# A change to a kernel

A Trainium2 kernel in Tile. Each change is traced through the code before it is run; then its result is given, and at the end why.

## The inputs

From the reference program:

~~~python
D_MODEL = 1024
BATCH = 1
SEQ = 1024
DEPTH = 2
N_MIXERS = 2
N_A = (DEPTH + 1) // 2
N_B = DEPTH // 2
N_META = 16
EXPAND = 2
E_CONV = EXPAND * D_MODEL
CONV_WIDTH = 3
E_MLSTM = EXPAND * D_MODEL
N_HEADS = 4
DV = E_MLSTM // N_HEADS
DK = DV // 2
QK = N_HEADS * DK
CHUNK = 64
RMS_EPS = 1e-6
kernel_name = "hybrid_shortconv_mlstm_interleaved"
_drawn_inputs = setup_inputs
def setup_inputs(seed: int = 0) -> dict:
    key = jax.random.key(seed)
    ks = jax.random.split(key, 12)
    f32 = jnp.float32
    x = jax.random.normal(ks[0], (BATCH, SEQ, D_MODEL), f32)
    meta_tokens = jax.random.normal(ks[1], (N_META, D_MODEL), f32)
    norm_w = 1.0 + 0.05 * jax.random.normal(ks[2], (DEPTH, D_MODEL), f32)
    conv_in_w = jax.random.normal(ks[3], (N_A, D_MODEL, 4 * E_CONV), f32) * D_MODEL ** -0.5
    conv_w = jax.random.normal(ks[4], (N_A, CONV_WIDTH, E_CONV), f32) * CONV_WIDTH ** -0.5
    conv_out_w = jax.random.normal(ks[5], (N_A, E_CONV, D_MODEL), f32) * E_CONV ** -0.5
    n_in = 2 * QK + 3 * E_MLSTM + 2 * N_HEADS
    mlstm_in_w = jax.random.normal(ks[6], (N_B, D_MODEL, n_in), f32) * D_MODEL ** -0.5
    i_bias = 0.1 * jax.random.normal(ks[7], (N_B, N_HEADS), f32)
    f_bias = jnp.linspace(3.0, 6.0, N_HEADS, dtype=f32)[None, :] + 0.1 * jax.random.normal(ks[8], (N_B, N_HEADS), f32)
    mlstm_gate_b = jnp.concatenate([i_bias, f_bias], axis=-1)
    mlstm_head_norm_w = 1.0 + 0.05 * jax.random.normal(ks[9], (N_B, E_MLSTM), f32)
    mlstm_out_w = jax.random.normal(ks[10], (N_B, E_MLSTM, D_MODEL), f32) * E_MLSTM ** -0.5
    final_norm_w = 1.0 + 0.05 * jax.random.normal(ks[11], (D_MODEL,), f32)
    return {"x": x, "meta_tokens": meta_tokens, "norm_w": norm_w, "conv_in_w": conv_in_w,
            "conv_w": conv_w, "conv_out_w": conv_out_w, "mlstm_in_w": mlstm_in_w,
            "mlstm_gate_b": mlstm_gate_b, "mlstm_head_norm_w": mlstm_head_norm_w,
            "mlstm_out_w": mlstm_out_w, "final_norm_w": final_norm_w}
def setup_inputs(seed=0):
    import zlib
    import numpy as np
    out = dict(_drawn_inputs(seed))
    spreads = {}
    factors = {'mlstm_head_norm_w': 4.128}
    for name, (base, spread) in spreads.items():
        noise = np.random.default_rng([zlib.crc32(name.encode()), seed]).standard_normal(out[name].shape)
        drawn = base * np.exp(spread * noise) if base else spread * noise
        out[name] = __import__('jax').numpy.asarray(drawn.astype(out[name].dtype))
    for name, factor in factors.items():
        out[name] = (out[name] * factor).astype(out[name].dtype)
    return out
~~~

## The kernel

This version passes the check below. Parts that the changes do not touch are left out, as marked.

~~~python
from contextlib import ExitStack
from copy import copy
from functools import partial
import concourse.bass as bass
import concourse.tile as tile
from concourse import bass_isa, mybir
from concourse._compat import with_exitstack
F32 = mybir.dt.float32
F16 = mybir.dt.float16
I32 = mybir.dt.int32
AF = mybir.ActivationFunctionType
ALU = mybir.AluOpType
AX = mybir.AxisListType
PSUM = bass.MemoryType.PSUM
DRAM = bass.MemoryType.DRAM
P = 128
# ... lines 17 to 25 left out
DV = 512
NC = 4
CHUNK = SEQ // NC
EPS = 1e-6
HALF = 512
RISE = 18
SPLIT0 = ((slice(0, 264), slice(264, 528)), (slice(528, 784), slice(784, 1040)))
SPLIT1 = tuple(tuple(slice(NMETA + p * 512 + i * 256, NMETA + p * 512 + (i + 1) * 256) for i in range(2)) for p in range(2))
WT = 12
UT = 7
QKV_SCALE = 2.0 ** -16
TINY = 2.0 ** -100
OPS = ("P1", "P2", "P6", "P5", "P7", "P3", "P4")
PASSES = ((0, 0), (0, 1), (1, 0))
def pair(t, *idx):
    return tuple(x[idx] for x in t)
@with_exitstack
def trunk(ctx, tc, hx, wci, wco, wqk, wv, woz, wg, wmo, cw, nw, gb, hnw, fnw, out):
    nc = tc.nc
    const = ctx.enter_context(tc.tile_pool(name="const", bufs=1))
    small = ctx.enter_context(tc.tile_pool(name="small", bufs=4))
    wraw = ctx.enter_context(tc.tile_pool(name="wraw", bufs=3))
    wsum = ctx.enter_context(tc.tile_pool(name="wsum", bufs=2))
    whl = ctx.enter_context(tc.tile_pool(name="whl", bufs=5))
    big = ctx.enter_context(tc.tile_pool(name="big", bufs=1))
    bounce = ctx.enter_context(tc.tile_pool(name="bounce", bufs=4, space=DRAM))
    spreading = {}
    class Largest:
        def __init__(self, mx, name, k=1, by_dram=False):
            if mx.shape[1] > k:
                m1 = small.tile([P, 2], F32, tag="m1", name=f"m0_{name}")[:, :k]
                nc.vector.tensor_reduce(out=m1, in_=mx.rearrange("p (k n) -> p k n", k=k), axis=AX.X, op=ALU.max)
                mx = m1
            self.name, self.all = name, []
            for i in range(k):
                if "psum" in spreading and not by_dram:
                    t = spreading["psum"](f"all_{name}_{i}")[:, :P]
                    nc.tensor.matmul(t, mx[:, i : i + 1].broadcast_to([P, P]), ident, start=True, stop=True)
                else:
                    row = bounce.tile([1, P], F32, tag="row", name=f"row_{name}_{i}")
                    nc.sync.dma_start(row.rearrange("o (p n) -> (o p) n", n=1), mx[:, i : i + 1])
                    t = spreading["pool"].tile([P, P], F32, tag="all", name=f"all_{name}_{i}")
                    nc.sync.dma_start(t, row.partition_broadcast(P))
                self.all.append(t)
        def get(self):
            m1 = small.tile([P, 2], F32, tag="m1", name=f"m1_{self.name}")[:, : len(self.all)]
            for i, t in enumerate(self.all):
                nc.vector.tensor_reduce(out=m1[:, i : i + 1], in_=t, axis=AX.X, op=ALU.max)
            return m1
    def exponent(mx, name):
        m1 = (mx if isinstance(mx, Largest) else Largest(mx, name)).get()
        nc.vector.tensor_scalar(out=m1, in0=m1, scalar1=TINY, scalar2=None, op0=ALU.max)
        e = small.tile([P, 1], I32, tag="e", name=f"e_{name}")
        nc.vector.tensor_scalar(out=e, in0=m1.bitcast(I32), scalar1=0x7F800000, scalar2=None, op0=ALU.bitwise_and)
        return e
    def block_scale(mx, t, name):
        e = exponent(mx, name)
        s = small.tile([P, 1], F32, tag="s", name=f"s_{name}", bufs=8)
        inv = small.tile([P, 1], F32, tag="inv", name=f"inv_{name}", bufs=8)
        nc.vector.tensor_scalar(out=s.bitcast(I32), in0=e, scalar1=-1.0, scalar2=float((254 + t) << 23), op0=ALU.mult, op1=ALU.add)
        nc.vector.tensor_scalar(out=inv.bitcast(I32), in0=e, scalar1=float(t << 23), scalar2=None, op0=ALU.subtract)
        return s, inv
    def times(a, b, name, tag="ds"):
        t = small.tile([P, 1], F32, tag=tag, name=name, bufs=8)
        nc.vector.tensor_scalar(out=t, in0=a, scalar1=b, scalar2=None, op0=ALU.mult)
        return t
    def absmax(out_, in_, axis=AX.X):
        nc.vector.tensor_reduce(out=out_, in_=in_, axis=axis, op=ALU.max, apply_absolute_value=True)
    def split(dst, raw, s, eng=None, only=("hi", "lo")):
        hi, lo = dst
        if "hi" in only:
            if s is None:
                nc.scalar.copy(hi, raw)
            else:
                nc.scalar.activation(hi, raw, AF.Identity, scale=s)
        if "lo" in only:
            if s is None:
                (eng or nc.vector).tensor_tensor(out=lo, in0=raw, in1=hi, op=ALU.subtract)
            else:
                nc.vector.scalar_tensor_tensor(out=lo, in0=raw, scalar=s, in1=hi, op0=ALU.mult, op1=ALU.subtract)
# ... lines 106 to 117 stand in the diff
        def load(self, which=(0, 1)):
            self.r = self.r or [None, None]
            for i in which:
                r = self.raws[i] if self.raws else wraw.tile([P, 2, 512], F32, tag="raw", name=f"r{i}_{self.name}")
                nc.sync.dma_start(r, self.src[:, 2 * i : 2 * i + 2])
                self.r[i] = r
        def largest(self, which=(0, 1)):
# ... lines 125 to 131 stand in the diff
            if len(self.seen) == self.mx.shape[1]:
                if self.by_call:
                    self.m0 = small.tile([P, 1], F32, tag="m0", name=f"m0_{self.name}", bufs=2)
                    nc.vector.tensor_reduce(out=self.m0, in_=self.mx, axis=AX.X, op=ALU.max)
                else:
                    self.top = Largest(self.mx, self.name, by_dram=self.raws is not None)
        def spread(self):
            self.top = Largest(self.m0, self.name)
        def largest_in(self, *quarters):
            if self.mx is None:
                self.mx = small.tile([P, 4], F32, tag="mx4", name=f"mx_{self.name}", bufs=1)
            for i in quarters:
                absmax(self.mx[:, i : i + 1], self.r[i // 2][:, i % 2, :])
            self.found(quarters)
        def scales(self):
            self.s, self.inv = block_scale(self.top, WT, self.name)
            if self.layer is not None:
                self.ds = times(self.inv, inv_u[self.layer], f"ds_{self.name}")
        def sum(self, i):
            (a11, a12), (a21, a22) = ([r[:, x, :] for x in range(2)] for r in self.r)
            if i % 2 == 0:
                self.sums.append(wsum.tile([P, 2, 512], F32, tag="sum", name=f"s{i}_{self.name}"))
            t = self.sums[i // 2]
            s1, s2 = self.sums[0][:, 1, :], self.sums[0][:, 0, :]
# ... lines 156 to 161 stand in the diff
            elif step == "b":
                self.put(self.sums[0], ("P6", "P5"), step, only)
            elif step == "c":
                self.put(self.sums[1], ("P7", "P3"), step, only)
            elif self.a21:
                self.put(self.r[1], ("A21", "P4"), step, only)
            else:
                self.put(self.r[1][:, 1:2, :], ("P4",), step, only)
        def stages(self):
            if self.plain:
                if self.r is None:
                    self.load()
                yield
                if self.mx is None:
                    self.largest()
                yield
# ... lines 178 to 184 stand in the diff
            if self.r is None:
                self.load()
            if self.mx is None:
                self.largest()
            self.scales()
            if not self.sums:
                for i in range(4):
                    self.sum(i)
            yield
            for step in "abcd":
                self.operands(step)
                yield
    class GateUnit:
        def __init__(self, src, name):
            self.src, self.name, self.left = src, name, 2
        def stages(self):
            raw = wraw.tile([P, 2, 512], F32, tag="raw", name=f"raw_{self.name}")[:, 0, :]
            nc.sync.dma_start(raw, self.src)
            mx = small.tile([P, 2], F32, tag="mx", name=f"mx_{self.name}")[:, 0:1]
            absmax(mx, raw)
            top = Largest(mx, self.name)
            yield
            self.s, self.inv = block_scale(top, WT, self.name)
            self.w = whl.tile([P, 2, 512], F16, tag="whi", name=f"whl_{self.name}").rearrange("p a (k c) -> p (a k) c", c=128)
            split((self.w[:, :, 0:64], self.w[:, :, 64:128]), raw.rearrange("p (k c) -> p k c", c=64), self.s)
            yield
    units = {}
    order = []
    def announce(key, unit, by_steps=True):
        units[key] = unit
        if by_steps:
            order.append(unit)
        else:
            unit.left = 0
    def all_stages():
        for u in order:
            for _ in u.stages():
                u.left -= 1
                yield
    prep = all_stages()
    def step():
        next(prep, None)
    def ready(key):
        u = units[key]
        while u.left:
            step()
        return u
    def take(key):
        ready(key)
        return units.pop(key)
    class Operands:
        def __init__(self, groups, spare=None, s=None, t1=0):
            self.first = t1
            self.q = [list(q) + [None] for q, _ in groups]
            for q, t in zip(self.q, spare or [q[3] for q in self.q]):
                q[4] = t
            self.dst = [d for _, d in groups]
            self.s = s
        def hi(self, x, i, gs=None):
            for g in gs or range(len(self.q)):
                o, q = self.dst[g][x][0], self.q[g][i]
                if self.s is None:
                    nc.scalar.copy(o, q)
                else:
                    nc.scalar.activation(o, q, AF.Identity, scale=self.s)
        def lo(self, x, i, gs=None, eng=None):
            for g in gs or range(len(self.q)):
                (o_hi, o), q = self.dst[g][x], self.q[g][i]
                if self.s is None:
                    (eng or nc.vector).tensor_tensor(out=o, in0=q, in1=o_hi, op=ALU.subtract)
                else:
                    nc.vector.scalar_tensor_tensor(out=o, in0=q, scalar=self.s, in1=o_hi, op0=ALU.mult, op1=ALU.subtract)
        def put(self, x, i):
            for g in range(len(self.q)):
                self.hi(x, i, (g,))
                self.lo(x, i, (g,))
        def sub(self, o, a, b, eng, gs=None):
            for g in gs or range(len(self.q)):
                q = self.q[g]
                (eng or nc.vector).tensor_tensor(out=q[o], in0=q[a], in1=q[b], op=ALU.subtract)
        def t1(self, eng=None, gs=None):
            self.sub(self.first, 1, 0, eng, gs)
        def t2(self, eng=None):
            self.sub(4, 3, self.first, eng)
        def t3(self, eng=None):
            self.sub(1, 3, 1, eng)
        def t4(self, eng=None):
# ... lines 272 to 301 left out
    for j in range(NJ):
        announce(f"xc{j}", Unit(wci[2 * j], f"xc{j}", a21=j == 0, layer=0, plain=j == 0))
        announce(f"zb{j}", Unit(wci[2 * j + 1], f"zb{j}", a21=j == 0, layer=0, plain=j == 0))
        G = j // 4 - 1
        if j % 4 == 0 and j > 0 and G < 2 or j == NJ - 1:
            for g in (2, 3) if j == NJ - 1 else (G,):
                for i in range(2):
                    announce(f"co{g}_{i}", Unit(wco[g, i], f"co{g}_{i}"), (g, i) != (NG - 1, 1))
    for hd in range(NH + 1):
        if hd == 0:
            announce("g", GateUnit(wg, "g"))
        if hd < NH:
            for which in (1, 0) if hd == 0 else (0, 1):
                announce(f"{'qk'[which]}{hd}", Unit(wqk[which, hd], f"{'qk'[which]}{hd}", which == 1), hd > 0)
# ... lines 316 to 318 left out
        if hd < NH:
            for i in range(2):
                announce(f"v{hd}_{i}", Unit(wv[hd, i], f"v{hd}_{i}", True), hd > 0 or i > 0)
            for which in range(2):
                for i in range(2):
                    announce(f"{'oz'[which]}{hd}_{i}", Unit(woz[which, hd, i], f"{'oz'[which]}{hd}_{i}", layer=1))
# ... lines 325 to 334 left out
    ident16 = const.tile([P, P], F16, name="ident16")
# ... lines 336 to 342 left out
    spreading["pool"] = l0.enter_context(tc.tile_pool(name="largest", bufs=3, side="right", reuse_waits="tile"))
    nws, inv_u, s_u = [], [], []
    with tc.tile_pool(name="rise", bufs=1, space=PSUM) as p:
        spreading["psum"] = lambda name: p.tile([P, 512], F32, name=name)
        rise = p.tile([P, P], F32, name="rise")
        for _ in range(RISE // 2):
            nc.tensor.matmul(rise, ones, ones, start=True, stop=True)
        for i in range(2):
            mx = small.tile([P, 1], F32, tag="mx", name=f"mx_nw{i}")
            absmax(mx, nw_sb[:, i, :])
            s, inv = block_scale(mx, UT, f"nw{i}")
# ... lines 354 to 362 left out
        for _ in range(RISE - RISE // 2):
            nc.tensor.matmul(rise, ones, ones, start=True, stop=True)
        del spreading["psum"]
    class Rstd:
        def __init__(self, tmp, acc, n, blocks, name, sums=None):
            self.tmp, self.acc, self.n, self.blocks, self.name = tmp, acc, n, blocks, name
            self.sums = acc[:, 1024 - blocks :] if sums is None else sums[:, :blocks]
            self.opened, self.r, self.banks = False, None, set()
        def add(self, term, blocks, last):
            for i, b in enumerate(blocks):
                mm(self.sums[: self.n, b : b + 1], term[:, i * self.n : (i + 1) * self.n], ones[:, :1], not self.opened, last)
                self.opened = True
        def root(self, blocks=None):
# ... lines 376 to 379 left out
            nc.scalar.activation(r, self.sums[: self.n, b], AF.Sqrt, scale=1.0 / D, bias=eps[: self.n])
# ... lines 381 to 391 left out
        def beside(self, acc):
            other = copy(self)
            other.acc, other.banks = acc, set()
# ... lines 395 to 400 left out
    class Normed:
        def __init__(self, pool, i, cols, name, spare=None):
            self.i, self.cols = i, cols
            n = cols[0].stop - cols[0].start
            self.rooms = tiles = [pool.tile([P, 2, 2, 2, n], F32, name=f"u32_{name}_{r}") for r in range(2)]
# ... lines 406 to 421 left out
    class Squares:
        def __init__(self, pool, w, name):
            self.pool, self.w, self.name = pool, w, name
            self.room = pool.tile([P, 2, 2, w], F32, name=f"ssq_{name}")
            self.sums, self.terms = [None, None], [[], []]
            self.quarters, self.squares = [], []
        def square(self):
            nh, hv = self.quarters.pop(0)
            if self.sums[nh] is not None:
                sq = self.pool.tile([P, 2, self.w], F32, tag="sq", name=f"sq_{self.name}", bufs=3)
                self.squares.append((nh, sq))
            else:
                self.sums[nh] = sq = self.room[:, nh]
                self.terms[nh].append(sq)
            nc.scalar.activation(sq, hv, AF.Square)
        def add(self, eng):
            nh, sq = self.squares.pop(0)
            o = self.sums[nh]
            eng.tensor_tensor(out=o, in0=o, in1=sq, op=ALU.add)
# ... lines 441 to 445 left out
    def pool(stack, name, **kw):
        return stack.enter_context(tc.tile_pool(name=name, reuse_waits="tile", **{"bufs": 1, **kw}))
# ... lines 448 to 452 left out
    with l0:
# ... lines 454 to 468 left out
        uo0 = [[tuple(p.tile([P, 2, TH], F16, name=f"u0_{r}_{x}_{i}") for x in ("hi", "lo")) for i in range(len(OPS))] for r, p in enumerate((kept_pool, ub_b))]
# ... lines 470 to 480 left out
        with ExitStack() as n0:
            nt = pool(n0, "nt0")
            b12 = tuple(nt.tile([P, 4, TH], F16, name=f"b12_{x}") for x in ("hi", "lo"))
# ... lines 484 to 504 left out
            def product(acc, a, b, fresh):
                feed(
                    spans(acc), lambda kt: pair(unit.ops[a], slice(None), slice(kt * P, (kt + 1) * P)),
                    lambda kt, c: pair(u.dst[kt // 2][b], slice(None), kt % 2, c), 4, fresh,
                )
            with by_hand(mybir.EngineType.PE):
# ... lines 511 to 522 left out
                zb, following = units["zb0"], units["xc1"]
                zb.by_call = following.by_call = True
                zb.load((0,))
# ... lines 526 to 553 left out
                zb.load((1,))
# ... lines 555 to 569 left out
                zb.largest((0,))
# ... lines 571 to 576 left out
                zb.largest((1,))
# ... lines 578 to 585 left out
                zb.spread()
# ... lines 587 to 615 left out
                following.largest((0,))
# ... lines 617 to 620 left out
                following.largest((1,))
# ... lines 622 to 643 left out
        gt = tuple(tmp.tile([P, 7, 2, TH], F16, name=f"g_{x}") for x in ("hi", "lo"))
        def project(name, on11, on12, on21, on22):
            unit = take(name)
            ops = unit.ops
# ... lines 648 to 650 left out
            def run(x, acc, fresh):
                i = OPS.index(x)
                feed(spans(acc), lambda kt: pair(ops[x], slice(None), slice(kt * P, (kt + 1) * P)), lambda kt, c: pair(uo0[kt // 2][i], slice(None), kt % 2, c), 4, fresh)
# ... lines 654 to 676 left out
        def conv_tile(j, g, between):
            xt = row_tile("xz", f"x_{j}")
            c2 = []
            project(
                f"xc{j}",
# ... lines 682 to 690 left out
            if j == NJ - 1:
                for un in range(2):
                    units[f"co3_{un}"].largest()
# ... lines 694 to 706 left out
            project(
                f"zb{j}",
# ... lines 709 to 713 left out
        class Lane:
            def __init__(self, ops, new, pieces, quarter):
                self.ops, self.new, self.pieces, self.quarter = ops, new, pieces, quarter
        def add_product(name, groups, inv_g, copies, hook=None, direct_in=None, order=None):
            by_products = isinstance(inv_g, dict)
            taken = {}
            for un, gi in order or [(un, gi) for un in range(2) for gi in range(len(groups))]:
                lanes = groups[gi]
                if un not in taken:
                    unit = units.pop(f"{name}_{un}") if by_products else take(f"{name}_{un}")
                    taken[un] = unit.ops, None if by_products else times(unit.inv, inv_g, f"ds_{name}_{un}")
# ... lines 725 to 727 left out
                ops, ds = taken[un]
                if by_products:
                    ds = inv_g[un, gi]
                def run(op, lanes, accs, fresh):
                    for lane, acc in zip(lanes, accs):
                        for pieces in lane.pieces(acc):
                            for n in range(6):
                                (q, kt), passes = ((n // 2, n % 2), ((0, 0), (1, 0), (0, 1))) if by_products else ((n % 3, n // 3), PASSES)
                                a, b = passes[q]
                                for o, m, cols, opens in pieces:
                                    mm(
                                        o, ops[op][a][:, kt * 256 + m * P : kt * 256 + (m + 1) * P], lane.ops[op][b][:, kt, cols],
# ... lines 740 to 784 left out
        def whole_lane(ops, m):
            return Lane(
                ops, lambda name: used(acc_tile(name)),
# ... lines 788 to 790 left out
        def part_lane(ops, split):
            n = split[0].stop - split[0].start
            return Lane(
                ops, lambda name: acc_tile(name)[:, :, :n],
# ... lines 795 to 805 left out
        def conv_out(G, inv_g, hook=None):
            add_product(f"co{G}", [[whole_lane(ops_in(gt), m) for m in range(2)]], inv_g, copy_two, hook)
        def group_ops(G, g32, mxg):
            s, inv = block_scale(mxg, WT, f"g{G}")
            if G == 3:
                flat = g32.rearrange("p e a n -> p e (a n)")
                for cs, ops in zip(SPLIT0, part_ops):
                    moving_ops([([flat[:, 2 * kh : 2 * kh + 2, c] for kh in range(2) for c in cs], ops)], s, nc.gpsimd)
# ... lines 814 to 821 left out
        for j in range(NJ):
# ... lines 823 to 826 left out
            if j == NJ - 1:
                early = pool(ahead, "ahead", side="right")
                for un in range(2):
                    unit = units[f"co3_{un}"]
                    unit.raws = [early.tile([P, 2, 512], F32, name=f"early_{un}_{i}") for i in range(2)]
# ... lines 832 to 838 left out
            absmax(m_new[:, jj : jj + 1], g_new[:, jj].rearrange("p a n -> p (a n)"))
# ... lines 840 to 856 left out
        uo = tuple(ub.tile([P, 7, 4, HALF], F16, name=f"u1_{x}") for x in ("hi", "lo"))
        um = ub.tile([P, KT, 48], F16, name="um")
# ... lines 859 to 862 left out
        free = [t for ops in uo0[0] for t in ops]
        def kept_tile(dtype=F16, n=TOK):
            t = free.pop().rearrange("p a n -> p (a n)")
            return (t.bitcast(F32) if dtype == F32 else t)[:, :n]
        kt_ = tuple([kept_tile() for _ in range(2)] for _ in range(2))
        qt = tuple([kept_tile(n=SEQ) for _ in range(2)] for _ in range(2))
# ... lines 869 to 871 left out
        def kept_at(which, mh, nh):
            t, off = {"k": (kt_, NMETA), "q": (qt, 0)}[which]
            return tuple(x[mh][:, off + nh * HALF : off + (nh + 1) * HALF] for x in t)
# ... lines 875 to 882 left out
        def plain(ops, mh, kt, sl=slice(0, P)):
            x = (("P1", "P2"), ("A21", "P4"))[mh][kt // 4]
            o = (kt % 4) * P
            return pair(ops[x], slice(None), slice(o + sl.start, o + sl.stop))
        def meta_products(ops, pm, opened=False):
            for mh in range(2):
                for kt in range(KT):
                    w = plain(ops, mh, kt)
# ... lines 891 to 893 left out
        def meta_keys(pm, name):
# ... lines 895 to 898 left out
            for mh in range(2):
                keep(tuple(x[mh][:, :NMETA] for x in kt_), k32[:, mh])
# ... lines 901 to 909 left out
        def decays(hd, room):
            dec = room[:, : SEQ - CHUNK].rearrange("p (c n) -> p c n", c=NC - 1)
            nc.sync.dma_start(room[:, : SEQ - CHUNK], i_d[hd : hd + 1, NMETA + CHUNK :].partition_broadcast(P))
            return dec
        def room(x):
            t = uo[0][:, OPS.index(x)]
            return t[:, 0:2], t[:, 2:4]
        units["co3_1"].rooms = {"a": room("P7"), "b": room("P4"), "c": room("P3"), "d": room("P6")}
# ... lines 918 to 936 left out
        u32 = Normed(nt, 1, halves, "b", [x.room.rearrange("p a b n -> p (a b n)")[:, : 2 * HALF].rearrange("p (a n) -> p a n", a=2) for x in sqs])
# ... lines 938 to 943 left out
        for unit in (k_unit, q_unit, v_unit):
            unit.by_call = True
# ... lines 946 to 948 left out
        rstds, rs, at = [None, None], [None, None], [None, None]
        def square(part):
            sqs[part].square()
        def add(part, eng):
            sqs[part].add(eng)
# ... lines 954 to 981 left out
        plan = {
            (0, 0, "P2"): [(square, 0), (k_unit.largest, (0,))],
            (0, 0, "P6"): [(table,)],
            (0, 0, "P5"): [(k_unit.largest, (1,))],
# ... lines 986 to 995 left out
            (0, 1, "P2"): [(k_unit.operands, "a"), (q_unit.load, (1,)), (square, 1), (u32.gain, 2, second), (q_unit.largest, (0,)), (k_sum, 2)],
            (0, 1, "P6"): [(rooted, 0), (k_sum, 3)],
            (0, 1, "P5"): [(spread, 0), (copied, 0), (scale, 0, 0, first), (scale, 2, 0, first, pool_)],
            (0, 1, "P7"): [(u.hi, "P1", 0, first), (scale, 0, 0, second), (scale, 2, 0, second, pool_), (q_unit.largest, (1,))],
# ... lines 1000 to 1013 left out
        with by_hand(mybir.EngineType.PE):
# ... lines 1015 to 1030 left out
            def run(which, x, i, fresh=False):
                ops = unit_of[which].ops[x]
                feed(
                    [(acc[which][:, i], slice(None))], lambda kt: pair(ops, slice(None), slice(kt * P, (kt + 1) * P)),
                    lambda kt, c: pair(u_ops[x], slice(None), kt, c), 4, fresh,
                )
            def copy_acc(which, i, t):
                nc.scalar.activation(t, acc[which][:, i], AF.Identity, scale=qkv)
            def axpy(which, i, t):
                nc.vector.scalar_tensor_tensor(out=t, in0=acc[which][:, i], scalar=qkv, in1=t, op0=ALU.mult, op1=ALU.add)
            more = rs[0][:, :HALF]
            of = {("k", 0, 0): w_tiles[0], ("q", 0, 0): w_tiles[1], ("k", 1, 1): w_tiles[2], ("q", 1, 1): more, ("k", 0, 1): w_tiles[0], ("q", 0, 1): w_tiles[1]}
            def kept(which, mh, nh):
                v = of[which, mh, nh]
                keep(kept_at(which, mh, nh), v)
                if which == "q":
                    for c, run in ((1, slice(CHUNK, HALF)),) if nh == 0 else ((2, slice(0, CHUNK)), (3, slice(CHUNK, HALF))):
                        nc.scalar.copy(qd[c][:, mh], v[:, run])
            rooms = [[cpp.tile([P, 528], F32, tag="cp", name=f"c_{x}{i}").bitcast(F16)[:, :1024].rearrange("p (a n) -> p a n", a=2) for i in range(2)] for x in "kq"]
            k_unit.rooms["c"], q_unit.rooms["c"] = rooms
# ... lines 1051 to 1098 left out
            sq_rooms = [nt.tile([P, 2, 264], F32, tag="sq", name=f"d_{i}", bufs=3).rearrange("p a n -> p (a n)").bitcast(F16) for i in range(3)]
            k_unit.rooms["d"] = [t[:, :1024].rearrange("p (a n) -> p a n", a=2) for t in sq_rooms[:2]]
            q_unit.rooms["d"] = [sq_rooms[2][:, i * 512 : (i + 1) * 512].rearrange("p (a n) -> p a n", a=1) for i in range(2)]
            v_unit.load()
            run("k", "P3", 1)
            rows = [t.rearrange("p a b c n -> p (a b c n)") for t in u32.rooms]
            left = [t[:, 3 * TOK :] for t in rows]
            rows = [t[:, i * TOK : (i + 1) * TOK] for t in rows for i in range(3)]
            gate, real = sqs[0].room.rearrange("p a b n -> p (a b n)")[: 32 + NH, :TOK], slice(NMETA, TOK)
# ... lines 1108 to 1116 left out
            nc.scalar.activation(ga, gf, AF.Abs)
            k_unit.operands("d")
            q_unit.operands("d")
            v_unit.largest()
# ... lines 1121 to 1165 left out
            meta_products(k_unit.ops, km, True)
# ... lines 1167 to 1201 left out
    def project(name, sc, on11, on12, on21, on22, fresh_tile=w_tile, tokens_out=False, extra=None, during=None):
        unit = take(name)
        ops, s = unit.ops, unit.s
# ... lines 1205 to 1207 left out
        def run(x, acc, fresh):
            if not tokens_out:
                feed([(acc, slice(None))], lambda kt: pair(ops[x], slice(None), slice(kt * P, (kt + 1) * P)), lambda kt, c: pair(u_ops[x], slice(None), kt, c), 4, fresh)
                return
            for kt in range(4):
                for q, (a, b) in enumerate(PASSES):
                    for t in range(4):
                        mm(
                            acc[:, t * P : (t + 1) * P], u_ops[x][b][:, kt, t * P : (t + 1) * P], ops[x][a][:, kt * P : (kt + 1) * P],
# ... lines 1217 to 1248 left out
        if extra:
            extra(ops)
# ... lines 1251 to 1253 left out
    v_m, kw_m, p_m = (spots[0].bitcast(F16)[:NR, i : i + n] for i, n in ((0, DV), (DV, 256), (DV + 256, CHUNK)))
    one_m = one.tile([NR, 1], F16, name="one_m")
# ... lines 1256 to 1259 left out
    ones16 = one.tile([P, 1], F16, name="ones16")
    nc.vector.memset(ones16, 1.0)
    def q_or_k(hd, which, ip=None):
        if which == 0:
            dec = decays(hd, ip.tile([P, SEQ - CHUNK], F32, name=f"dec{hd}"))
        def at(mh, nh):
            return kept_at("qk"[which], mh, nh)
        def kept(mh, nh):
            def f(v):
                keep(at(mh, nh), v)
                if which == 0:
# ... lines 1271 to 1273 left out
        def kept_acc(acc, ds):
            keep_acc(at(1, 0), acc)
            if which == 0:
                nc.vector.scalar_tensor_tensor(out=qd[1][:, 1], in0=acc[:, CHUNK:], scalar=QKV_SCALE, in1=dec[:, 0], op0=ALU.mult, op1=ALU.mult)
        def meta_k(ops):
            pm = s_tile(f"km{hd}")[:, :96]
            meta_products(ops, pm)
            meta_keys(pm, f"k32_{hd}")
        return project(
            f"{'qk'[which]}{hd}",
# ... lines 1284 to 1288 left out
            extra=meta_k if which else None,
        )
    def score_units(hd, s_q, s_k):
        mx = small.tile([P, 2, 2], F32, tag="mxqk", name=f"mxqk{hd}", bufs=1)
        for i, t in enumerate((qt, kt_)):
            for mh in range(2):
                absmax(mx[:, i, mh : mh + 1], t[0][mh])
        mq = Largest(mx.rearrange("p a b -> p (a b)"), f"qk{hd}", 2).get()
# ... lines 1297 to 1319 left out
    def values(hd, at, during):
        v = tuple(at.tile([P, 8, DV], F16, name=f"v{x}_{hd}") for x in ("hi", "lo"))
        kv = small.tile([P, 2], F32, tag="kv", name=f"kv{hd}", bufs=2)
        for un in range(2):
# ... lines 1324 to 1327 left out
            def meta_v(ops):
                pm = s_tile(f"vm{hd}_{un}")
                meta_products(ops, pm[:, :96])
                sums = pm[:, :96].rearrange("p (m n) -> p m n", m=2)
                v32 = small.tile([P, 2, NMETA], F32, tag="k32", name=f"v32_{hd}_{un}", bufs=2)
                nc.scalar.activation(v32, sums[:, :, 32:48], AF.Identity, scale=qkv)
                nc.vector.scalar_tensor_tensor(out=v32, in0=sums[:, :, 0:NMETA], scalar=qkv, in1=v32, op0=ALU.mult, op1=ALU.add)
# ... lines 1335 to 1359 left out
    class Attention:
# ... lines 1361 to 1367 left out
        def weighted_keys(self):
# ... lines 1369 to 1373 left out
            for c in range(NC - 1):
                ps = s_tile(f"kw{hd}_{c}")
                room = n32[0][:, 0] if c == 0 else n32[1][:, 1 + c]
                t = tuple(room.bitcast(F16).rearrange("p (x b n) -> p x b n", x=2, b=2)[:, x] for x in range(2))
# ... lines 1378 to 1387 left out
        def decayed_queries(self, c):
            t = tuple(self.at.tile([P, 2, CHUNK], F16, tag=f"qd{x}", name=f"qd{x}{self.hd}_{c}", bufs=2) for x in ("hi", "lo"))
            split(t, qd[c], self.c_q)
            self.qdc[c] = t
        def weights(self, c):
# ... lines 1393 to 1412 left out
            p = tuple(at.tile([P, CHUNK + P], F16, tag=f"p{x}", name=f"p{x}{hd}_{c}", bufs=3) for x in ("hi", "lo"))
# ... lines 1414 to 1425 left out
        def state(self, v, c):
# ... lines 1427 to 1444 left out
            t = tuple(at.tile([P, 2, DV], F16, tag=f"st{x}", name=f"st{x}{hd}_{c}", bufs=2) for x in ("hi", "lo"))
# ... lines 1446 to 1507 left out
        def norms(self, half, km):
# ... lines 1509 to 1524 left out
            nc.scalar.activation(den, pd, AF.Abs)
# ... lines 1526 to 1533 left out
    class Gates:
        def __init__(self, hd, zt, mxh):
            self.hd, self.zt, self.mxh = hd, zt, mxh
        def apply(self, which, un, mh, nh, t, eng=None):
            et = 2 * un + mh
            nv = n32[nh][:, et, :]
            if which == 0:
# ... lines 1541 to 1546 left out
        def magnitude(self, et, nh):
            absmax(self.mxh[:, 4 * nh + et : 4 * nh + et + 1], n32[nh][:, et, :])
        def run(self, which, un, during=None):
            name = f"{'oz'[which]}{self.hd}_{un}"
            fn = AF.Silu if which else AF.Sigmoid
            def done(mh, nh):
                def f(t):
                    nc.scalar.activation(t, t, fn)
                    self.apply(which, un, mh, nh, t)
                return f
            def done_acc(acc, ds):
                t = self.zt(f"f_{name}")
                nc.scalar.activation(t, acc, fn, scale=ds)
                self.apply(which, un, 1, 0, t)
# ... lines 1561 to 1568 left out
    def whole_lane(ops, m):
        return Lane(
            ops, acc_tile, lambda acc: [[(acc, m, slice(None), True)]],
            lambda un, mh, nh: h[:, mh * 4 + un * 2 + m, halves[nh]],
        )
    def part_lane(ops, split):
        return Lane(
            ops, lambda name: acc_tile(name).rearrange("p (a n) -> p a n", a=2),
# ... lines 1577 to 1579 left out
    def last_products(gates, zp, gp):
# ... lines 1581 to 1583 left out
        def room(x, i):
            t = uo[i][:, oi[x]]
            return t[:, 0:2], t[:, 2:4]
        def rooms32(x, i):
            return [r.bitcast(F32) for r in room(x, i)]
        unit = take(f"z{hd}_1")
        ops, ds = unit.ops, unit.ds
        units[f"mo{hd}_0"].rooms = {"b": room("P1", 0), "c": room("P1", 1), "d": room("P5", 0)}
        step()
        def run(x, acc, fresh):
            feed([(acc, slice(None))], lambda kt: pair(ops[x], slice(None), slice(kt * P, (kt + 1) * P)), lambda kt, c: pair(u_ops[x], slice(None), kt, c), 4, fresh)
# ... lines 1595 to 1602 left out
        gt1 = gp.tile([P, 2, 7, 2, n], F16, name="mg_last")
        gt0 = uo[1][:, 2:6].rearrange("p a b c -> p (a b c)")[:, : 2 * 7 * 2 * n].rearrange("p (x o k c) -> p x o k c", x=2, o=7, k=2)
        gs = {}
        for part, g, (spare, first) in ((1, gt1, rooms32("P6", 0)), (0, gt0, rooms32("P3", 0))):
            ops_g = {x: tuple(g[:, y, i] for y in range(2)) for i, x in enumerate(OPS)}
# ... lines 1608 to 1610 left out
        sums = {}
# ... lines 1612 to 1617 left out
        def square(part, quarter, by_ones=False):
            nh, hv = quarter
            fresh = (part, nh) not in sums
            if fresh:
                sums[part, nh] = places.pop(0)
            sq = sums[part, nh] if fresh else squares.pop(0)
# ... lines 1624 to 1626 left out
            elif not fresh:
                adds[part].append((sums[part, nh], sq))
        def add(part, eng):
            to, sq = adds[part].pop(0)
            eng.tensor_tensor(out=to, in0=to, in1=sq, op=ALU.add)
            squares.append(sq)
        def total(part, nh, term=None):
            term = sums[part, nh] if term is None else term
# ... lines 1635 to 1652 left out
        with by_hand(mybir.EngineType.PE):
# ... lines 1654 to 1709 left out
            def finish1():
                for nh in range(2):
                    total(1, nh, sums[1, nh])
# ... lines 1713 to 1792 left out
    for hd in range(NH):
# ... lines 1794 to 1815 left out
        with ExitStack() as st:
            gp = pool(st, f"gp{hd}")
            gt = tuple(gp.tile([P, 7, 2, HALF], F16, name=f"mg{x}_{hd}") for x in ("hi", "lo"))
# ... lines 1819 to 1825 left out
def _layout(x, meta_tokens, norm_w, conv_in_w, conv_w, conv_out_w, mlstm_in_w, mlstm_gate_b, mlstm_head_norm_w, mlstm_out_w, final_norm_w):
# ... lines 1827 to 1852 left out
    zb = np.zeros((28,), f32)
    gb = np.concatenate([b[:4], zb, b[4:], zb]).reshape(64, 1)
# ... lines 1855 to 1858 left out
def kernel(**inputs):
# ... lines 1860 to 1865 left out
    for name in _INS:
        a = np.ascontiguousarray(laid[name])
        arrays[f"in_{name}_dram"] = a
        args.append(nc.dram_tensor(f"in_{name}_dram", a.shape, mybir.dt.from_np(a.dtype), kind="ExternalInput").ap())
# ... lines 1870 to 1875 left out
~~~

## The check

Each version is built for the chip and then run in the instruction-level simulator with its race detector on. The run must end, and the outputs must be finite and agree with the reference within bounds. A version can fail by a data race, a semaphore race, a deadlock, NaN or inf, wrong values, a read of memory that it has not written, or a refusal by the build. The simulator fills memory that was never written with NaN and refuses most reads of bytes that still belong to an earlier tile. Tile gives a tile its slot at its first write; tiles of one tag take their slots in the order in which the code first writes them, while other ready work may be reordered; a deadlock over slots is found when the kernel is built. The race detector takes semaphore waits and drains, with what follows from them, as order. Queue order serves between TensorE's matmuls and transposes, except in the row-tile case below; on another engine it does not order a compute instruction's write after an earlier compute instruction's read, whatever the distance. It also counts as data races, when nothing orders them, two engines on one PSUM bank and 32-partition quadrant, reads included; two matmuls from different row tiles of one tiling mode into one bank and quadrant; and two Pool instructions in which different Q7 cores both read or both write the same 16 partitions, the cores being counted from each operand's start partition. A wait on an engine's compute instruction covers its earlier compute instructions. Most reads of SBUF or PSUM bytes last written under another tensor's name are refused, padding included.

## Change 1, to the kernel above

~~~diff
--- before.py
+++ after.py
@@ -106,12 +106,14 @@
     class Unit:
         def __init__(self, src, name, a21=False, layer=None, plain=False):
             self.src, self.name, self.a21, self.layer, self.plain, self.left = src, name, a21, layer, plain, 5
-            self.ops, self.r, self.mx, self.rooms, self.sums, self.raws, self.seen, self.by_call = {}, None, None, {}, [], None, set(), False
+            self.ops, self.r, self.mx, self.rooms, self.sums, self.raws, self.seen, self.by_call, self.made = {}, None, None, {}, [], None, set(), False, set()
+        def room(self, tag):
+            if tag not in self.rooms:
+                self.rooms[tag] = tuple(whl.tile([P, 2, 512], F16, tag=x, name=f"{x}{tag}_{self.name}") for x in ("whi", "wlo"))
+            return self.rooms[tag]
         def put(self, raw, names, tag, only=("hi", "lo")):
             n = raw.shape[1]
-            if tag not in self.rooms:
-                self.rooms[tag] = tuple(whl.tile([P, 2, 512], F16, tag=x, name=f"{x}{tag}_{self.name}") for x in ("whi", "wlo"))
-            t = self.rooms[tag]
+            t = self.room(tag)
             split(pair(t, slice(None), slice(0, n)), raw, self.s, only=only)
             for i, x in enumerate(names):
                 self.ops[x] = pair(t, slice(None), i)
@@ -125,7 +127,8 @@
             if self.mx is None:
                 self.mx = small.tile([P, 2], F32, tag="mx", name=f"mx_{self.name}")
             for i in which:
-                absmax(self.mx[:, i : i + 1], self.r[i].rearrange("p a b -> p (a b)"))
+                r = self.r[i].rearrange("p a b -> p (a b)")
+                nc.scalar.activation(self.room("a")[0].rearrange("p a b -> p (a b)"), r, AF.Abs, accum_out=self.mx[:, i : i + 1])
             self.found(which)
         def found(self, which):
             self.seen |= set(which)
@@ -156,6 +159,7 @@
             o, a, b, op = ((s1, a21, a22, ALU.add), (s2, s1, a11, ALU.subtract), (t[:, 0, :], a11, a21, ALU.subtract), (t[:, 1, :], a12, s2, ALU.subtract))[i]
             nc.gpsimd.tensor_tensor(out=o, in0=a, in1=b, op=op)
         def operands(self, step, *only):
+            self.made.add(step)
             only = only or ("hi", "lo")
             if step == "a":
                 self.put(self.r[0], ("P1", "P2"), step, only)
@@ -178,7 +182,7 @@
                 self.scales()
                 yield
                 for step in "ad":
-                    if step not in self.rooms:
+                    if step not in self.made:
                         self.operands(step)
                     yield
                 return
~~~

### Trace

1. Hunks in order.
- `Unit.__init__` gains `self.made = set()`. A new `room(tag)` creates the `whi`/`wlo` pair (pool `whl`, bufs=5, `[P, 2, 512]` F16), and `put` calls it.
- `largest`: VectorE `absmax` becomes a ScalarE `AF.Abs` over 1024 elements. It writes the hi tile of room "a" and puts `accum_out` into `self.mx[:, i : i + 1]`, F32.
- `operands` records its step.
- plain `stages` tests `self.made` in place of `self.rooms`.

2. What does `accum_out` hold? The Trainium skill's ScalarE tables page states that the accumulator output adds the fp32 results along the free dim. So `mx` is now a sum of 1024 absolute values, not a maximum. The name `largest` is no longer true, and the consequence has to be carried through.

3. `Largest` takes the maximum over columns and partitions of these sums, and no element exceeds its own row's sum. `exponent` masks with `0x7F800000`, so `s` and `inv` remain exact reciprocal powers of two. fp16 overflow is impossible, because the scale only shrinks.

4. Is precision lost? For a Gaussian row the sum is about 0.8 * 1024 = 817 sigma, against a maximum near 5 sigma: 2^7 to 2^8 larger. With `WT = 12` sigma lands near 5 to 10 instead of about 2^10. Hi at 8 has residual up to about 2^-8. Lo holds that residual with 11 bits, and its subnormal step is 2^-24. The floor is 2^-25 against 2^3, about 2^-28 relative. The hi/lo pair still carries some 22 bits.

5. Fixed constant: `QKV_SCALE = 2.0 ** -16` does not follow the scale. Before: 2^10 (weight) * 2^7 (activation) * 2^5 (root of 1024) * 2^-16 = 2^6. Now it is about 2^-1 to 2^-2. Kept as an fp16 pair, the hi residual is at most about 2^-12 and lo has a step near 2^-24, so the error is about 1e-7 relative. That is small. The scale is already data dependent, and `unit.s` is carried out of `project` beside `ops`, with `s_q, s_k` passed to `score_units`. Their uses are left out.

6. Operand legality: the input is SBUF F32, the output is an F16 view of 1024 contiguous elements, the accumulator is a `[P, 1]` F32 slice. The Trainium skill names Abs as a filler function in every table set, and it is already used for `ga`. The raw weights are small, so the F16 scratch stays finite. The accumulated destination is F32, not narrow. Whether the accumulator starts fresh for each instruction the Trainium skill does not say outright; it describes the output as the sum along the free dim.

7. Scratch overlap: Abs writes the hi tile of "a", and later `split` writes the same tile, then the matmuls read it. Both writes go through one tile, so Tile orders them. Reads of `mx` follow a tracked ScalarE write. When `put` writes only `n` rows the rest is never used as an operand: `names` covers the written slices.

8. Does the skip logic break? With the old test, zb0's early room would make `if step not in self.rooms` skip "a" and leave `P1`, `P2` absent. `if step not in self.made` closes that: only `operands` adds to it. Other units with rooms given in advance run "abcd" unconditionally or, as co3_1, k0 and q0, have `operands` called by hand.

9. Rooms replaced after `largest`: `units["co3_1"].rooms = {"a": room("P7"), ...}` comes after `units[f"co3_{un}"].largest()`. The first whi tile then has only the Abs writes and frees. Its wlo partner is never written, so it takes no slot. `mo{hd}_0` likewise either has no "a" yet or gets a fresh one in `put`. Nothing reads the abandoned bytes.

10. Slots of `whi`, five in all. Start: xc0 a, d; zb0 a, d; xc1 a = 5. Middle: the current unit has 4 plus the next unit's a = 5, claimed one stage earlier. Last conv tile: co3_0 a is held through zb15, co2_0 and co2_1, leaving 4, exactly one unit's need; the next unit's a waits for the current unit's products, which do not need it.

11. Layer 1 start: co3_0 holds 4, the gate unit's `whi` tile is the fifth, and k a at `(0, 0, "P2")` and q a at `(0, 1, "P2")` must wait for co3_0 rooms. Later k a, b and q a, b with v a make five, since c and d of k and q have other rooms and the gates are computed before `v_unit.largest()`. The bodies between are left out, so whether a cycle stands there is open.

12. Weighing: the sum is a safe upper bound costing about eight bits of unused headroom. Slot pressure rises but each wait leads to earlier products. The riskiest access is the early Abs write into room "a", closed for operands by `if step not in self.made`. The forecast is a pass, with slot deadlock and then accuracy as the remaining risks.

Verdict before the run: it passes the check (chance of passing: 69 in 100).

### Result

The version deadlocked.

~~~text
DeadlockException: Deadlock detected!
Tile r1_co2_1_8982 (needed by I-8983, InstDMACopy from kernel.py::124) is waiting for a slot of tag 'raw' of pool 'wraw' (bufs=3); all of that tag's slots are held by r0_co2_0_8748, r0_co2_1_8980, r1_co2_0_8750.
Tile whia_co3_1_8733 (needed by I-8735, InstActivation from kernel.py::131) is waiting for a slot of tag 'whi' of pool 'whl' (bufs=5); all of that tag's slots are held by whia_co3_0_8722, whia_zb15_8499, whib_zb15_8579, whic_zb15_8635, whid_zb15_8692.
If the tiles on a line above must be live at the same time, raise bufs= for their tag or give some of them another tag.
  line 1875, in kernel: with tile.TileContext(nc, schedule_with_timeline_sim=True) as tc:
~~~

## Trying a fix

The second line says `whia_co3_1_8733`, needed by Activation I-8735 at line 131, gets no `whi` slot: `whia_co3_0_8722` has one, zb15's a to d the other four. For `j == NJ - 1`, `largest` runs on both co3 units before `project` of zb15, so `self.room("a")` asks for 4 + 2 = 6 of 5. Step 10 counted only co3_0's. I-8735 likely holds up ScalarE work that zb15's products need before they release. The first line's `raw` wait, co2_0's two tiles plus `r0_co2_1_8980`, likely follows. A repair must find these maxima without a `whl` slot; `absmax` does. Units with `left` zero, such as k0, q0 and v0_0, also claim "a" outside the stage order, so they get the same guard.

~~~diff
--- before.py
+++ after.py
@@ -129,5 +129,8 @@
             for i in which:
                 r = self.r[i].rearrange("p a b -> p (a b)")
-                nc.scalar.activation(self.room("a")[0].rearrange("p a b -> p (a b)"), r, AF.Abs, accum_out=self.mx[:, i : i + 1])
+                if self.raws or not self.left:
+                    absmax(self.mx[:, i : i + 1], r)
+                else:
+                    nc.scalar.activation(self.room("a")[0].rearrange("p a b -> p (a b)"), r, AF.Abs, accum_out=self.mx[:, i : i + 1])
             self.found(which)
         def found(self, which):
~~~

Both co3 units and the units outside `order` claim no room before their operands, so zb15's four tiles leave one slot for co2_0's a, as before the change. The other units that call `largest` keep ScalarE's sum and claim a one stage early, which is 4 + 1 slots. Risks are a second slot wait in layer 1 that this one hid, and accuracy with sums as scales, with v0_0 and v0_1 scaled differently. A pass is somewhat more likely than not. Chance of passing: 62 in 100.

The patched version passed the check.

The pass confirms that co3's early claims set off the wait and that sums, in the units that keep them, suit the check's bounds; it was not run on a chip. The patch cures the fault but gives up the sum for co3, k0, q0 and v0_0. The last three were not tested alone. "claim a one stage early" is false for zb0 and xc1, whose `largest` is called by hand; in plain xc0, `stages` would claim two yields early, unless a left-out line finds its maximum before. ScalarE's hold-up and the `raw` wait's origin guess at left-out lines. "A repair must find these maxima without a `whl` slot" is too strong: a larger `bufs`, which the message offers, was not tried.

## Why change 1 failed

Tile gives a tile its slot at its first write, and tiles of one tag are first written in code order. A scratch write made ahead of its unit's turn therefore takes a place in the rotation ahead of every later claim.

Before the change `absmax` wrote only `mx`, from pool `small`. The early calls of `largest` then took no room, and a unit without given rooms claimed `whi` first in `put`, when its operands were made.

The edge by which zb15's slots stay held is not named by the message.

On a chip. The build stops while the instructions are being ordered, so no program exists and nothing reaches a chip.

On a chip. The build stops while the instructions are being ordered, so no program exists and nothing reaches a chip.

The trace in hindsight. Step 10 went wrong. For the last conv tile it counted "co3_0 a is held through zb15, co2_0 and co2_1, leaving 4" and left out co3_1, although the printed loop `for un in range(2):` calls `largest()` on both.

Step 9 had met the co3_1 tile and was content that it "has only the Abs writes and frees". A tile must get a slot before it can free one, and at that point none is free.

Step 10 also closed with "the next unit's a waits for the current unit's products, which do not need it", an assumption that no quoted line supported. Step 12 repeated it as "each wait leads to earlier products", and the message shows a wait for zb15's slots that never resolved.

Step 11's layer 1 claim was not tested as traced: the first build stopped, and in the patched version `largest` on k0, q0 and v0_0 claims no early room. Step 8 holds: the patched version still lets zb0 claim room "a" early, and `made` keeps its operands from being skipped.

To carry over. When a reduction starts using a rotating tile as scratch, list every call made ahead of its unit's turn and count each such claim against the tag's `bufs` at that point, including tiles that would free at once after their write. A count above `bufs` means a wait, and a deadlock only if what must free a held slot depends on the waiting write, so follow that too.
